# A change to a kernel

A Trainium2 kernel in raw Bass. Each change is traced through the code before it is run; then its result is given, and at the end why.

## The inputs

From the reference program:

~~~python
D_MODEL = 1024
BATCH = 1
SEQ = 256
DEPTH = 2
CHUNK = 64
N_MIXERS = 4
Q_BLOCK = 128
EPS = 1e-6
GMLP_CHUNK = 128
GMLP_WIDTH = 1024
GMLP_GROUPS = 8
GMLP_GROUP_DIM = GMLP_WIDTH // GMLP_GROUPS
DIFF_HEADS = 8
DIFF_HEAD_DIM = 64
DIFF_V_DIM = 2 * DIFF_HEAD_DIM
FOX_HEADS = 16
FOX_HEAD_DIM = 64
RNN_WIDTH = 1280
RNN_BLOCKS = 16
RNN_BLOCK_DIM = RNN_WIDTH // RNN_BLOCKS
RNN_CONV = 4
RGLRU_C = 8.0
D_FF = 2816
FFN_CONV = 3
REL_BUCKETS = 32
REL_MAX_DIST = 128
N_A = (DEPTH - 0 + N_MIXERS - 1) // N_MIXERS
N_B = (DEPTH - 1 + N_MIXERS - 1) // N_MIXERS
N_C = (DEPTH - 2 + N_MIXERS - 1) // N_MIXERS
N_D = (DEPTH - 3 + N_MIXERS - 1) // N_MIXERS
DEPTH_2 = 1
D_MIX = D_MODEL
MLA_HEADS = 8
MLA_NOPE = 64
MLA_ROPE = 32
MLA_V = 64
MLA_Q_RANK = 384
MLA_KV_RANK = 256
ROPE_BASE = 10000.0
MOBA_HEADS = 8
MOBA_HEAD_DIM = 64
MOBA_BLOCK = 256
MOBA_TOPK = 3
FFN_RES = 0.5
NEG_INF = -1e30
D_IN = sum(IN_SPLITS)
D_CAT = MLA_HEADS * MLA_V + MOBA_HEADS * MOBA_HEAD_DIM
def setup_inputs(seed=0):
    out = dict(first_inputs(seed))
    for name, value in second_inputs(seed + 1).items():
        if name != "x":
            out[name + "_2"] = value
    return out
def setup_inputs(seed=0):
    import zlib
    import numpy as np
    out = dict(_drawn_inputs(seed))
    spreads = {}
    factors = {'ffn_conv_b': 4.255,
     'ffn1_norm_2': 8.0,
     'mix_norm_2': 8.0,
     'mla_q_norm_2': 8.0,
     'mla_kv_norm_2': 8.0,
     'ffn2_norm_2': 23.134,
     'final_norm_2': 7.412}
    for name, (base, spread) in spreads.items():
        noise = np.random.default_rng([zlib.crc32(name.encode()), seed]).standard_normal(out[name].shape)
        drawn = base * np.exp(spread * noise) if base else spread * noise
        out[name] = __import__('jax').numpy.asarray(drawn.astype(out[name].dtype))
    for name, factor in factors.items():
        out[name] = (out[name] * factor).astype(out[name].dtype)
    return out
~~~

## The kernel

This version passes the check below. Parts that the changes do not touch are left out, as marked.

~~~python
import math
from contextlib import ExitStack
import concourse.bass as bass
from concourse import mybir
F32 = mybir.dt.float32
F32R = mybir.dt.float32r
I32 = mybir.dt.int32
ALU = mybir.AluOpType
ACT = mybir.ActivationFunctionType
AX_X = mybir.AxisListType.X
P = 128
T = 256
TT = T // P
D = 1024
KT = D // P
FF = 2816
NF = FF // P
W = 1024
RAWS = 5
RING = 8
EPS = 1e-6
NEG = -1.0e30
HEADS = 8
# ... lines 24 to 61 left out
def build_program(nc, io):
    with ExitStack() as ctx:
        def sb(name, shape, dt=F32):
            return ctx.enter_context(nc.sbuf_tensor(name, shape, dt))
        def ps(name, shape):
            return ctx.enter_context(nc.psum_tensor(name, shape, F32))
        def sem(name):
            return ctx.enter_context(nc.semaphore(name))
# ... lines 70 to 76 stand in the diff
        c4h = sb("c4_high", [P, T], F32R)
        c4l = sb("c4_low", [P, T], F32R)
# ... lines 79 to 85 stand in the diff
        otk = sb("otk", [P, 2, TT, P])
        dist = sb("dist", [P, SC])
# ... lines 88 to 92 left out
        ones = sb("ones", [P, P])
        diag = big2[:, 0:TT * P].rearrange("p (t q) -> p t q", t=TT)
        rtc = sb("rtc", [P, 4])
        stdc = sb("stdc", [P, 4])
        eps = sb("eps", [P, 1])
# ... lines 98 to 104 stand in the diff
        lnsd = sb("lnsd", [P, TT])
        lnr = sb("lnr", [P, TT])
# ... lines 107 to 115 left out
        Y = ps("Y", [P, 4, 512])
        G = ps("G", [P, 4, 512])
        Z, PB = G[:, 2, :], G[:, 3, :]
# ... lines 119 to 130 stand in the diff
        wsT = big3[:, 0:D]
# ... lines 132 to 141 stand in the diff
        CR, rkv = facq[:], rkvs[:]
        csum = big2[:, 0:2 * T].rearrange("p (a t) -> p a t", a=2)
        cdiags = big2[:, 2 * T:4 * T].rearrange("p (i c) -> p i c", i=4)
        relw = otk[:].rearrange("p a b c -> p (a b c)")[0:32, 0:HEADS + REL]
        lamp = otk[:, 1, :, 0:DIFF_D]
# ... lines 147 to 149 left out
        def tok(t):
            return slice(t * P, (t + 1) * P)
        def half(c):
            return slice(c * 512, (c + 1) * 512)
# ... lines 154 to 160 left out
        ld = [sem(f"landed{s}") for s in range(RAWS)]
        hi = sem("high_split")
        lo = sem("low_split")
        used = sem("panels_used")
        x_in = [sem(f"x_in{t}") for t in range(TT)]
        xt_in = [sem(f"xT_in{q}") for q in range(4)]
        g0_in, gn_in, gp_in = sem("gain_first_in"), sem("gain_pre_in"), sem("gain_post_in")
        par_in, cst_in, ws_in, rel_in, pos_in, lam_in, out_sem = (
            sem(n) for n in ("par_in", "cst_in", "ws_in", "rel_in", "pos_in", "lam_in", "out_stored"))
        consts = sem("consts_set")
        x0h, x0l, rs0_r, d0_r, r0_ps, r0_r = (
            sem(n) for n in ("x0_high", "x0_low", "rs0_r", "diag0_r", "spread0", "spread0_r"))
        rs7_r = sem("rs7_r")
        fx_ps, fx_r, fx_T = sem("first_two_ps"), sem("first_two_r"), sem("first_two_turned")
        ws_masked, rowsum_r, off_r = sem("ws_masked"), sem("rowsum_r"), sem("off_r")
        relt_ps, relt_r, rel_wr, rel_rd, bias_r = (
            sem(n) for n in ("relt_ps", "relt_r", "rel_written", "rel_read", "bias_r"))
        pos_r, ang_r, sin_r, tab_r, dist_r = (sem(n) for n in ("pos_r", "ang_r", "sin_r", "tables_r", "dist_r"))
# ... lines 179 to 186 stand in the diff
        v_ps, vg_r, mv_s, lnsd_r, vhat_r, u_sc, u_r, m_r, vp_r, s_r = (
            sem(n) for n in ("v_first", "vg_r", "mean_var", "lnsd_r", "vhat_r", "u_scaled", "u_r", "mixed_r", "vp_r", "s_r"))
        ah, al = sem("a_high_r"), sem("a_low_r")
        v_r, qk_r, sc_r, nm_r, ex_r, at_r, T_r, pt_r, pv_r, ov_r, ss_r, ot_r = (
            sem(n) for n in ("v_r", "qk_r", "scores_r", "negmax_r", "exp_r", "attn_r", "turned", "turned_r",
                             "pv_r", "ov_r", "ss_r", "out_turned"))
        ssd_r, on_r = sem("ssd_r"), sem("on_r")
        cu_r, csq_r, csum_r, cms, cstd, cdiag, cbc, ch_r, cl_r, kr_ps, kr_r = (
            sem(n) for n in ("cu_r", "csq_r", "csum_r", "cms", "cstd", "cdiag", "cbc", "ch_r", "cl_r", "kr_ps", "kr_r"))
        kt_rot, cb_r, qu_ps, qt_r, mk_r, mlav_r = (sem(n) for n in ("kt_rot", "cb_r", "qu_ps", "qt_r", "mk_r", "mlav_r"))
        ku_ps = sem("ku_ps")
        dv, pc, ac = sem("vector_chain"), sem("pool_chain"), sem("scalar_chain")
# ... lines 199 to 210 left out
        def seen_turns(a, m):
            return a if a < HEADS else HEADS + 2 * (a - HEADS) + m
        def gate_up(f):
            return G[:, 2 * (f % 2):2 * (f % 2) + 2, :]
        def head_turned(e):
            return (Y if e < 3 else G)[:, e % 2, 0:T]
# ... lines 217 to 223 stand in the diff
            if t == 1 and c == 1:
                return used, STARTS[b]
            return y_done, 3 * (b - 1) + 2 * t + c + 1
        def sixth(b, t, i):
            return 6 * (b - 1) + 3 * t + i + 1
# ... lines 229 to 233 left out
        def _(sp):
            panels = io["panels"]
            def load(n):
                if n >= RAWS:
                    sp.wait_ge(lo, n - RAWS + 1)
                sp.dma_start(raw[:, n % RAWS, :], panels[n]).then_inc(ld[n % RAWS], 16)
            def gains(b):
                if b > 1:
                    sp.wait_ge(xn_r, 6 * (b - 1))
                sp.dma_start(gN[:], io["gains"][G_PRE + b:G_PRE + b + 1, :].to_broadcast([P, D])).then_inc(gn_in, 16)
                if b in POST:
                    if b > 1:
                        sp.wait_ge(h_r, 4 * (b - 1))
                    sp.dma_start(gP[:], io["gains"][G_POST + b - 1:G_POST + b, :].to_broadcast([P, D]))\
                        .then_inc(gp_in, 16)
            def x_part(q):
                sp.dma_start(xT[:, 2 * q:2 * q + 2, :], io["xT"][:, 2 * q:2 * q + 2, :]).then_inc(xt_in[q], 16)
# ... lines 251 to 254 left out
            x_part(2), x_part(3)
            load(4)
# ... lines 257 to 263 stand in the diff
            sp.dma_start(par[:], io["params"]).then_inc(par_in, 16)
            load(8)
            sp.dma_start(bsrow, io["b_s"].to_broadcast([P, D])).then_inc(ws_in, 16)
            load(9)
            sp.dma_start(posi[:, 0:T], io["pos_row"].to_broadcast([P, T])).then_inc(pos_in, 16)
            sp.dma_start(posi[:, T:T + TT], io["pos_col"]).then_inc(pos_in, 16)
            def table_rows(a):
                src = bass.AP(scratch, P - 1 - 16 * a, [[REL - 1, 16], [16 * REL, HEADS], [1, T]])
                sp.dma_start(bias[16 * a:16 * a + 16, :, P:SC], src).then_inc(rel_rd, 16)
            for n in range(10, PANELS):
# ... lines 274 to 276 left out
                if n == FFN0 + 2:
                    sp.wait_ge(vp_r, 2)
                    sp.wait_ge(rel_wr, 16)
                    sp.dma_start(lamrow.rearrange("p a b -> p (a b)"),
                                 io["lam"].to_broadcast([P, 4 * DIFF_D])).then_inc(lam_in, 16)
                if FFN0 + 18 <= n < FFN0 + 50 and (n - FFN0 - 18) % 4 == 0:
                    table_rows((n - FFN0 - 18) // 4)
                if n == MIX + 24:
                    sp.wait_ge(kr_r, 1)
# ... lines 286 to 288 left out
            for t in range(TT):
                for c in range(2):
                    sp.wait_ge((out0_r, out1_r)[c], t + 1)
                    sp.dma_start(io["out"][tok(t), half(c)], xn[:, t, half(c)]).then_inc(out_sem, 16)
            sp.wait_ge(out_sem, 64)
        @block.gpsimd
        def _(pool):
# ... lines 296 to 301 stand in the diff
            pool.dma_start(scratch_ap.rearrange("e (r c) -> e r c", c=REL),
                           relt[:].unsqueeze(1).to_broadcast([HEADS, 16, REL])).then_inc(rel_wr, 16)
            pool.wait_ge(ws_in, 32)
            g.memset(wsT.rearrange("p (g t) -> p g t", g=KT)[64:128, :, 0:64], 0.0).then_inc(ws_masked, 1)
# ... lines 306 to 308 left out
            ang, turn, tmp = posf[:, 0, 0:T], rot[:], krt[:]
# ... lines 310 to 314 left out
            for bits in (6, 15, 24, None):
                part = rest if bits is None else math.floor(rest * 2.0 ** bits) / 2.0 ** bits
# ... lines 317 to 328 left out
            g.tensor_tensor(dist[:], dist[:], cst[:, K_MASK:K_MASK + SC], ALU.subtract).then_inc(dist_r, 1)
# ... lines 330 to 337 left out
            g.tensor_copy(bias[:, :, 0:P], bias[:, :, SC - P:SC]).then_inc(bias_r, 1)
        @block.scalar
        def _(act):
            s = nc.scalar
            made = [0]
            def upto(last):
                for n in range(made[0], min(last, PANELS - 1) + 1):
                    if n >= RING:
                        act.wait_ge(used, n - RING + 1)
                    act.wait_ge(ld[n % RAWS], 16 * (n // RAWS) + 16)
                    s.copy(WH[:, n % RING, :], raw[:, n % RAWS, :]).then_inc(hi, 1)
                    made[0] = n + 1
# ... lines 350 to 353 left out
            def y_square(b, t, c):
                act.wait_ge(*y_there(b, t, c))
                s.activation(sqj[:, t, half(c)], Y[:, 2 * t + c, :], ACT.Square,
                             accum_out=ss1[:, t, c:c + 1]).then_inc(y_sq, 1)
            def y_root(b, t):
                act.wait_ge(y_sq, quarter(b, t, 1))
                act.wait_ge(yb_r, eighth(b, t))
# ... lines 361 to 377 stand in the diff
            def boundary(b, func):
                base = STARTS[b]
                if b in POST:
# ... lines 381 to 386 left out
                    y_square(b, 1, 0), y_square(b, 1, 1)
# ... lines 388 to 395 stand in the diff
                h_rms(b, 1)
# ... lines 397 to 399 left out
            def final_norm():
                for t in range(TT):
                    h_rms(7, t)
                    act.wait_ge(hg_r, t + 1)
                    act.wait_ge(rs7_r, t + 1)
                    s.activation(xn[:, t, half(0)], xn[:, t, half(0)], ACT.Copy, scale=rs2[:, t:t + 1])\
                        .then_inc(out0_r, 1)
            def first_two(ph, base):
                for t in range(TT):
# ... lines 409 to 412 left out
                    s.copy(first2[:, t, :], G[:, t, :]).then_inc(fx_r, 1)
                    upto(base + 7 + t)
            def share(f, base, left):
                seen = base + (FFN_AT["u", f] if f >= 2 else 2 + f)
                todo = min(seen + RING, PANELS - 1) + 1 - made[0]
                upto(made[0] - 1 + -(-todo // left))
            def lows_out(ph, base, f):
                act.wait_ge(used, base + FFN_AT["u", f] + 1)
                s.copy(lows[:, f % 2, :, :], gate_up(f)[:, :, T:2 * T]).then_inc(lw_r, 1)
            def hidden_high(ph, f):
                act.wait_ge(pr, ph * NF + f + 1)
                s.copy(AH[:, f % KT, :], wc[:, f % 2, 1, 0:T]).then_inc(hh, 1)
# ... lines 425 to 433 left out
            def conv_ffn(ph, base):
                def last_tap(f):
# ... lines 436 to 442 left out
                    for m in range(2):
                        c = c0 + 4 * m
                        last = s.activation(wb[:, f % 2, m, 0:T], src[m], ACT.Identity,
                                            bias=par[:, c + 3:c + 4], scale=par[:, c + 2:c + 3])
# ... lines 447 to 483 left out
            def exps(a):
# ... lines 485 to 488 left out
                for m in range(2):
                    s.activation(wb[:, b, m, 0:P], wa[:, b, m, 0:P], ACT.Exp, bias=nm[:, b, m:m + 1],
                                 accum_out=sm[:, b, m:m + 1])
                    last = s.activation(wb[:, b, m, P:SC], wa[:, b, m, P:SC], ACT.Exp, bias=nm[:, b, 2 + m:3 + m],
                                        accum_out=sm[:, b, 2 + m:3 + m])
# ... lines 494 to 576 left out
            def squares_out(e):
                act.wait_ge(ov_r, e + 1)
                for t in range(TT):
                    last = s.activation(rot[:, t * P:(t + 1) * P], otok[:, t, e, :], ACT.Square,
                                        accum_out=ss[:, t, e:e + 1])
# ... lines 582 to 641 left out
            for t in range(TT):
                s.copy(mobaV[:, t, :], G[:, t, :]).then_inc(v_r, 1)
            upto(B + 9)
            for k, (first, last_) in enumerate(((0, 2), (2, 4), (4, 5))):
                act.wait_ge(cu_r, k + 1)
                s.activation(csq[:, first:last_, :], craw[:, first:last_, :], ACT.Square).then_inc(csq_r, 1)
                if k < 2:
                    upto(B + 11 + 2 * k)
            for k in range(5):
                col = (C_QN + k) if k < 3 else (C_KVN + k - 3)
                s.activation(CH[k], craw[:, k, :], ACT.Copy, scale=par[:, col:col + 1]).then_inc(ch_r, 1)
# ... lines 653 to 655 left out
            s.activation(stdc[:, 0:2], Z[:, 4:6], ACT.Sqrt, bias=eps[:], scale=1.0 / Q_RANK)
            s.activation(stdc[:, 2:4], Z[:, 6:8], ACT.Sqrt, bias=eps[:], scale=1.0 / KV_RANK).then_inc(cstd, 1)
# ... lines 658 to 664 stand in the diff
            turned_out(8, 0), turned_out(8, 1)
            upto(B + 19)
# ... lines 667 to 685 left out
            for t in range(TT):
                s.activation(mlaV[:, t, :], G[:, 1 - t, :], ACT.Copy, scale=rtc[:, 2 + t:3 + t]).then_inc(mlav_r, 1)
# ... lines 688 to 705 left out
        def _(dve):
# ... lines 707 to 709 left out
            def upto(last):
                for n in range(made[0], min(last, PANELS - 1) + 1):
                    dve.wait_ge(hi, n + 1)
                    v.tensor_tensor(WL[:, n % RING, :], raw[:, n % RAWS, :], WH[:, n % RING, :].bitcast(F32),
                                    ALU.subtract).then_inc(lo, 1)
                    made[0] = n + 1
            def y_gained(b, t, c):
# ... lines 717 to 719 left out
                v.tensor_tensor(xn[:, t, half(c)], Y[:, 2 * t + c, :], gP[:, half(c)], ALU.mult).then_inc(yg_r, 1)
            def y_half_mean(b, t):
                v.tensor_scalar(bt1[:, t:t + 1], ss1[:, t, 0:1], 1.0 / D, EPS, ALU.mult, ALU.add).then_inc(yb_r, 1)
            def h_add(b, t):
                dve.wait_ge(y_std, eighth(b, t))
                link(v.reciprocal(rs1[:, t:t + 1], sd1[:, t:t + 1]))
                dve.wait_ge(yg_r, quarter(b, t, 1))
                for c in range(2):
                    v.scalar_tensor_tensor(out=h[:, t, half(c)], in0=xn[:, t, half(c)], scalar=rs1[:, t:t + 1],
                                           in1=h[:, t, half(c)], op0=ALU.mult, op1=ALU.add).then_inc(h_r, 1)
            def h_plus_y(b, t):
                for c in range(2):
# ... lines 732 to 740 stand in the diff
                if t == 0:
                    dve.wait_ge(gn_in, 16 * b)
                for k0, n in PARTS:
                    cols = slice(k0 * P, (k0 + n) * P)
                    v.scalar_tensor_tensor(out=xn[:, t, cols], in0=h[:, t, cols], scalar=rs2[:, t:t + 1],
                                           in1=gN[:, cols], op0=ALU.mult, op1=ALU.mult).then_inc(xn_r, 1)
            def x_low(b, t, i):
                dve.wait_ge(xh_r, sixth(b, t, i))
                v.tensor_tensor(x_rows(1, t, i), turned(t, i), x_rows(0, t, i).bitcast(F32), ALU.subtract)\
                    .then_inc(xl_r, 1)
            def boundary(b):
                base = STARTS[b]
                if b in POST:
                    y_gained(b, 0, 0)
# ... lines 755 to 780 stand in the diff
            def final_norm():
                dve.wait_ge(gn_in, 16 * 7)
                for t in range(TT):
# ... lines 784 to 790 stand in the diff
                    v.scalar_tensor_tensor(out=xn[:, t, half(1)], in0=h[:, t, half(1)], scalar=rs2[:, t:t + 1],
                                           in1=gN[:, half(1)], op0=ALU.mult, op1=ALU.mult).then_inc(out1_r, 1)
            def spread(ap, n):
                return ap.unsqueeze(1).to_broadcast([ap.shape[0], n, ap.shape[1]])
            def share(f, base, left):
                seen = base + (FFN_AT["u", f] if f >= 2 else 2 + f)
                todo = min(seen + RING - 1, PANELS - 1) + 1 - made[0]
                upto(made[0] - 1 + -(-todo // left))
# ... lines 799 to 806 left out
            def hidden_low(ph, f):
                dve.wait_ge(hh, ph * NF + f + 1)
                v.tensor_tensor(AL[:, f % KT, :], wc[:, f % 2, 1, 0:T], AH[:, f % KT, :].bitcast(F32), ALU.subtract)\
                    .then_inc(hl, 1)
            def ffn(ph, base, with_conv):
                upto(base + 8)
                if with_conv:
                    conv_ffn(ph, base)
                else:
# ... lines 816 to 822 stand in the diff
                        for m in range(2):
                            c = c0 + 4 * m + k
                            last = v.scalar_tensor_tensor(
                                out=wb[:, f % 2, m, T - n:T], in0=gate_of(f, m)[:, 0:n], scalar=par[:, c:c + 1],
# ... lines 827 to 832 stand in the diff
                    v.tensor_tensor(wc[:, f % 2, 1, 0:T], wc[:, f % 2, 0, 0:T], wb[:, f % 2, 1, 0:T], ALU.mult)\
                        .then_inc(pr, 1)
                for f in range(NF):
# ... lines 836 to 840 left out
                    if f == NF - 1:
# ... lines 842 to 852 stand in the diff
            def swiglu_ffn(ph, base):
                for f in range(NF):
                    if f >= 2:
                        summed(ph, f)
                        share(f, base, 3)
# ... lines 858 to 896 left out
            def x0_low(q):
                for k in (2 * q, 2 * q + 1):
                    dve.wait_ge(x0h, k + 1)
# ... lines 900 to 908 left out
            x0_low(3)
# ... lines 910 to 927 stand in the diff
            v.tensor_copy(posf[:, 0, :], posi)
            v.tensor_copy(posf[:, 1:3, :], posb).then_inc(pos_r, 1)
            upto(10)
            for t in range(TT):
# ... lines 932 to 936 left out
                if t == 0:
                    dve.wait_ge(r0_ps, 1)
                    v.tensor_copy(rkvs[:], Y[:, 1, 0:T]).then_inc(r0_r, 1)
# ... lines 940 to 958 left out
            def scale_u(k):
                dve.wait_ge(used, KT + 2 * k + 2)
# ... lines 961 to 1092 left out
            v.tensor_tensor(csum[:, 0, :], csum[:, 0, :], csq[:, 2, :], ALU.add).then_inc(csum_r, 1)
            for k in range(5):
                dve.wait_ge(ch_r, k + 1)
                col = (C_QN + k) if k < 3 else (C_KVN + k - 3)
                v.scalar_tensor_tensor(out=CL[k], in0=craw[:, k, :], scalar=par[:, col:col + 1],
                                       in1=CH[k].bitcast(F32), op0=ALU.mult, op1=ALU.subtract).then_inc(cl_r, 1)
# ... lines 1099 to 1110 left out
            v.tensor_tensor(krt[ROT:P, :], krt[ROT:P, :], rot[ROT:P, :], ALU.add).then_inc(kr_r, 1)
            dve.wait_ge(cbc, 1)
            v.tensor_tensor(CR, facq[:], PB[:, 0:T], ALU.mult)
            v.tensor_copy(rkv[0:64, :], PB[0:64, T:2 * T]).then_inc(cb_r, 1)
# ... lines 1115 to 1118 left out
            def outs(a):
                dve.wait_ge(pv_r, a + 1)
                dve.wait_ge(at_r, a + 1)
                for m in range(2):
                    for t in range(TT):
                        last = v.tensor_scalar(otk[:, a % 2, t, 64 * m:64 * m + 64],
                                               Z[:, T + t * P + 64 * m:T + t * P + 64 * m + 64],
                                               rs[:, a % 2, 2 * t + m:2 * t + m + 1], None, ALU.mult)
                last.then_inc(ov_r, 1)
# ... lines 1128 to 1134 stand in the diff
                                spread(CR, 2), ALU.mult).then_inc(qt_r, 1)
            def keys(u):
# ... lines 1137 to 1171 left out
            for a in range(12, 16):
# ... lines 1173 to 1178 left out
                outs(a)
                if a < 15:
# ... lines 1181 to 1187 stand in the diff
        @block.tensor
        def _(pe):
            mm = nc.tensor.matmul
            def ready(n):
                pe.wait_ge(lo, n + 1)
# ... lines 1193 to 1201 left out
            def wide_tile(n, out):
                pe.wait_ge(hi, n + 1)
# ... lines 1204 to 1211 left out
            def first_values():
                pe.wait_ge(hi, 1)
# ... lines 1214 to 1223 left out
            def values(b, n, q, out, t):
                ready(n)
                j = n % RING
                for k2 in range(2):
                    k = 2 * q + k2
                    part = sixth(b, t, min(k // 2, 2))
                    if b:
                        pe.wait_ge(xh_r, part)
                    else:
                        pe.wait_ge(x0h, k + 1)
                    hic, loc = WH[:, j, half(k2)], WL[:, j, half(k2)]
                    xh, xl = X2[:, k, 0, tok(t)], X2[:, k, 1, tok(t)]
                    mm(out, xh, hic, start=k == 0, stop=False)
                    mm(out, xh, loc, start=False, stop=False)
                    if b:
                        pe.wait_ge(xl_r, part)
                    else:
# ... lines 1241 to 1246 stand in the diff
                xh, xl = AH[:, slot, tok(t)], AL[:, slot, tok(t)]
                three = ((xh, WH, first, False), (xl, WH, False, False), (xh, WL, False, last))
                if last:
                    for c in range(2):
                        for x, w, start, stop in three:
                            end = mm(Y[:, 2 * t + c, :], x, w[:, j, half(c)], start=start, stop=stop)
                        end.then_inc(used if t == 1 and c == 1 else y_done, 1)
                    return
                for x, w, start, stop in three:
                    for c in range(2):
                        end = mm(Y[:, 2 * t + c, :], x, w[:, j, half(c)], start=start, stop=stop)
                if t == 1:
                    end.then_inc(used, 1)
            def turn_x(b, t, i):
                pe.wait_ge(xn_r, sixth(b, t, i))
# ... lines 1262 to 1264 left out
                last.then_inc(xt_r, 1)
            def tail(b, slots, early, hooks=None, first_at=None):
# ... lines 1267 to 1270 left out
                def part(i, t):
# ... lines 1272 to 1282 left out
                part(last, 1)
                if b < 7:
                    if not early:
                        turn_x(b, 0, 0), turn_x(b, 0, 1)
# ... lines 1287 to 1294 stand in the diff
                    turn_x(b, 1, i)
                for p in range(4):
                    last = values(b, n + p, p, out[1], 1)
# ... lines 1298 to 1309 left out
            def ffn(ph, base, b):
# ... lines 1311 to 1334 left out
                tail(b + 1, [f % KT for f in last], b < 6,
                     {(i, 0): (lambda f=f: hidden_seen(f)) for i, f in enumerate(last)})
            def scores(a):
# ... lines 1338 to 1344 stand in the diff
                    if a < 12:
                        q, k = qk[64 * m:64 * m + 64, b, 0, :], qk[64 * m:64 * m + 64, b, 1, :]
                    else:
                        q, k = qT[:, 2 * (a - 12) + m, :], kT[:, 2 * (a - 12) + m, :]
                    mm(out[:, 0:P], q[:, 0:P], k[:, 0:P], start=True, stop=True)
                    last = mm(out[:, P:SC], q[:, P:T], k[:, :], start=True, stop=True)
                last.then_inc(sc_r, 1)
            def turn(a, m):
                if a < HEADS:
                    pe.wait_ge(at_r, a + 1)
                else:
# ... lines 1356 to 1362 stand in the diff
                    last = nc.tensor.transpose(PB[:, c * P:(c + 1) * P], src[:, c * P:(c + 1) * P], ident)
                last.then_inc(T_r, 1)
            def weigh_values(a, m):
                pe.wait_ge(pt_r, seen_turns(a, m) + 1)
                if a and m == 0:
                    pe.wait_ge(ov_r, a)
                if a < HEADS:
                    at, vals, c0, w = wc[:, a % 2, 1, :], vg[:, :, a * P:(a + 1) * P], 0, P
                else:
                    V, e = (mobaV, 2 * (a - 8) + m) if a < 12 else (mlaV, 2 * (a - 12) + m)
                    at, vals, c0, w = wc[:, a % 2, m, :], V[:, :, e * 64:(e + 1) * 64], 64 * m, 64
                mm(Z[:, T + c0:T + c0 + w], at[:, 0:P], vals[:, 0, :], start=True, stop=True)
                mm(Z[:, T + P + c0:T + P + c0 + w], at[:, P:2 * P], vals[:, 0, :], start=True, stop=False)
                last = mm(Z[:, T + P + c0:T + P + c0 + w], at[:, 2 * P:3 * P], vals[:, 1, :], start=False, stop=True)
# ... lines 1377 to 1382 stand in the diff
                .then_inc(relt_ps, 1)
# ... lines 1384 to 1386 left out
            for t in range(TT):
                last = mm(Y[:, 1, t * P:(t + 1) * P], ones[:], diag[:, t, :], start=True, stop=True)
# ... lines 1389 to 1408 left out
            def gated(k):
                pe.wait_ge(al, k + 1)
# ... lines 1411 to 1487 left out
            def column_sums():
                pe.wait_ge(csum_r, 1)
                for q in range(2):
                    for t in range(TT):
                        c = 4 + 2 * q + t
                        last = mm(Z[:, c:c + 1], csum[:, q, tok(t)], ones[:, 0:1], start=True, stop=True)
                last.then_inc(cms, 1)
                pe.wait_ge(cu_r, 3)
                mm(Y[:, 3, 0:T], cst[:, K_PERM:K_PERM + P], krt[:], start=True, stop=True).then_inc(kr_ps, 1)
            def column_factors():
                pe.wait_ge(cdiag, 1)
# ... lines 1499 to 1513 stand in the diff
                if u < 2:
# ... lines 1515 to 1543 left out
            def mla_v():
# ... lines 1545 to 1547 left out
                for t in range(TT):
                    pe.wait_ge(mk_r, 3 + t)
                    for k in range(2):
                        xh, xl = CH[3 + k][:, tok(t)], CL[3 + k][:, tok(t)]
                        hic, loc = WH[:, j, half(k)], WL[:, j, half(k)]
                        mm(G[:, 1 - t, :], xh, hic, start=k == 0, stop=False)
                        mm(G[:, 1 - t, :], xh, loc, start=False, stop=False)
                        last = mm(G[:, 1 - t, :], xl, hic, start=False, stop=k == 1)
# ... lines 1556 to 1567 stand in the diff
            def out_rows(k):
                out_split(k)
                for t in range(TT):
                    rows(B + 24 + k, (k + 4) % KT, t, k == 0, False)
# ... lines 1572 to 1580 stand in the diff
            mla_q(3), mla_k(0), pair_out(11), mla_k(1)
            pe.wait_ge(mk_r, 1)
            pe.wait_ge(kt_rot, 16)
            scores(12)
            mla_k(2), mla_k(3), mla_v()
            pe.wait_ge(nm_r, 13)
            out_rows(0)
            pe.wait_ge(mlav_r, 2)
            for a in range(12, 15):
                turn(a, 0)
                pe.wait_ge(nm_r, a + 1)
# ... lines 1592 to 1603 stand in the diff
                weigh_values(15, 0)
                pair_out(14)
                weigh_values(15, 1)
            tail(6, [(k + 4) % KT for k in range(4, 8)], True,
                 {(0, 0): lambda: out_split(4),
# ... lines 1609 to 1664 left out
def kernel(**inputs):
# ... lines 1666 to 1708 left out
    io = {k[3:]: nc.dram_tensor(k, v.shape, mybir.dt.from_np(v.dtype), kind="ExternalInput").ap()
          for k, v in arrays.items()}
    io["out"] = nc.dram_tensor("out_y", (T, D), F32, kind="ExternalOutput").ap()
# ... lines 1712 to 1715 left out
~~~

## The check

Each version is built for the chip and then run in the instruction-level simulator with its race detector on. The run must end, and the outputs must be finite and agree with the reference within bounds. A version can fail by a data race, a semaphore race, a deadlock, NaN or inf, wrong values, a read of memory that it has not written, or a refusal by the build. The simulator fills memory that was never written with NaN and refuses most reads of bytes that still belong to an earlier tile.

## Change 1, to the kernel above

~~~diff
--- before.py
+++ after.py
@@ -70,7 +70,7 @@
         raw = sb("raw", [P, RAWS, W])
         WH = sb("w_high", [P, RING, W], F32R)
         WL = sb("w_low", [P, RING, W], F32R)
-        h = sb("h", [P, TT, D])
+        h = sb("h", [P, TT, D + 2])
         X2 = sb("x_parts", [P, KT, 2, T], F32R)
         AH = sb("a_high", [P, KT, T], F32R)
         AL = sb("a_low", [P, KT, T], F32R)
@@ -79,7 +79,7 @@
         gP = sb("gain_post", [P, D])
         gN = sb("gain_pre", [P, D])
         big1 = sb("big1", [P, 2048])
-        big2 = sb("big2", [P, 2048])
+        big2 = sb("big2", [P, 2052])
         big3 = sb("big3", [P, HEADS * SC])
         w3 = sb("w3", [P, 3, 2 * 2 * SC])
         qk = sb("qk", [P, 2, 2, T])
@@ -98,7 +98,7 @@
         junk = sb("junk", [P, 40])
         ss1, ss2 = sb("ss1", [P, TT, 2]), sb("ss2", [P, TT, 2])
         bt1, sd1, rs1 = (sb(n, [P, TT]) for n in ("bt1", "sd1", "rs1"))
-        bt, sd2, rs2 = (sb(n, [P, TT]) for n in ("bt", "sd2", "rs2"))
+        sd2, rs2 = (sb(n, [P, TT]) for n in ("sd2", "rs2"))
         g0 = sb("g0", [P, KT])
         lnst = sb("lnst", [P, TT, 2, 6])
         lnmv = sb("lnmv", [P, TT, 2])
@@ -119,12 +119,13 @@
         ident = cst[:, K_ID:K_ID + P]
         wa, wb, wc = (w3[:, i, :].rearrange("p (a b c) -> p a b c", a=2, b=2) for i in range(3))
         xn = w3[:, 1:3, :].rearrange("p a b -> p (a b)")[:, 0:TT * D].rearrange("p (t d) -> p t d", t=TT)
+        sqx = w3[:, 1:3, :].rearrange("p a b -> p (a b)")[:, 0:TT * (D + 2)].rearrange("p (t d) -> p t d", t=TT)
         posf = w3[:, 0, 0:3 * (T + TT)].rearrange("p (a b) -> p a b", a=3)
         posb = w3[:, 0, 3 * (T + TT):5 * (T + TT)].rearrange("p (a b) -> p a b", a=2).bitcast(I32)
         vg = big1[:].rearrange("p (t c) -> p t c", t=TT)
         sg = big1[:].rearrange("p (k t) -> p k t", k=KT)
-        u8 = big2[:].rearrange("p (k t) -> p k t", k=KT)
-        xT = big2[:].rearrange("p (k t) -> p k t", k=KT)
+        u8 = big2[:, 0:2048].rearrange("p (k t) -> p k t", k=KT)
+        xT = big2[:, 0:2048].rearrange("p (k t) -> p k t", k=KT)
         sqj = big2[:].rearrange("p (t d) -> p t d", t=TT)
         lows = big2[:, 0:4 * T].rearrange("p (f m t) -> p f m t", f=2, m=2)
         first2 = big1[:, 0:2 * 512].rearrange("p (t c) -> p t c", t=TT)
@@ -132,10 +133,10 @@
         off = big3[:, D:2 * D].rearrange("p (g t) -> p g t", g=KT)
         bsrow = big3[:, 2 * D:3 * D]
         bias = big3[:].rearrange("p (e c) -> p e c", e=HEADS)
-        otok = big2[:].rearrange("p (t e d) -> p t e d", t=TT, e=HEADS)
+        otok = big2[:, 0:2048].rearrange("p (t e d) -> p t e d", t=TT, e=HEADS)
         mobaV = big1[:, 0:1024].rearrange("p (t c) -> p t c", t=TT)
         mlaV = big1[:, 1024:2048].rearrange("p (t c) -> p t c", t=TT)
-        qT = big2[:].rearrange("p (e t) -> p e t", e=HEADS)
+        qT = big2[:, 0:2048].rearrange("p (e t) -> p e t", e=HEADS)
         kT = big3[:, 0:2048].rearrange("p (e t) -> p e t", e=HEADS)
         craw = w3[:, 0, 0:5 * T].rearrange("p (k t) -> p k t", k=5)
         csq = w3[:, 1, 0:5 * T].rearrange("p (k t) -> p k t", k=5)
@@ -179,8 +180,8 @@
         lam_s, lam_e = sem("lam_sums"), sem("lam_exp")
         y_done, y_sq, yg_r, yb_r, y_std, h_r = (
             sem(n) for n in ("y_done", "y_squares", "y_gained", "yb_r", "y_std", "h_r"))
-        h_sq0, h_sq1, bt_r, h_std, xn_r, xt_r, xh_r, xl_r, hg_r, out0_r, out1_r = (
-            sem(n) for n in ("h_squares0", "h_squares1", "bt_r", "h_std", "xn_r", "x_turned", "xh_r", "xl_r", "h_gained",
+        h_sq, h_std, xn_r, xt_r, xh_r, xl_r, hg_r, out0_r, out1_r = (
+            sem(n) for n in ("h_squares", "h_std", "xn_r", "x_turned", "xh_r", "xl_r", "h_gained",
                           "out0_r", "out1_r"))
         lw_r, sum_r, tap2, taps, ac_r, pr, hh, hl = (
             sem(n) for n in ("lows_r", "summed", "tap2", "taps_r", "gated", "product", "hid_high", "hid_low"))
@@ -217,7 +218,9 @@
         def score_banks(a):
             if a in (7, 13, 14, 15):
                 return G[:, 0:2, :]
-            return Y[:, 2:4, :] if a < 7 or a in (9, 11) else Y[:, 0:2, :]
+            return Y[:, 2:4, :] if a < 7 else Y[:, 0:2, :]
+        def pair_turned(a):
+            return (Y[:, 2, :] if a < 11 else PB)[:, 0:T]
         def turned_two(f, m):
             return Y[:, 1 + f, m * T:(m + 1) * T]
         def y_there(b, t, c):
@@ -257,7 +260,7 @@
             sp.dma_start(relw, io["rel"]).then_inc(rel_in, 16)
             load(5), load(6)
             for t in range(TT):
-                sp.dma_start(h[:, t, :], io["x"][t]).then_inc(x_in[t], 16)
+                sp.dma_start(h[:, t, 0:D], io["x"][t]).then_inc(x_in[t], 16)
             sp.dma_start(cst[:], io["consts"]).then_inc(cst_in, 16)
             load(7)
             sp.dma_start(wsT, io["w_s"]).then_inc(ws_in, 16)
@@ -296,6 +299,7 @@
             link = linker(pool, pc)
             g = nc.gpsimd
             g.memset(ones[:], 1.0)
+            g.memset(h[:, :, D:D + 1], (EPS * D) ** 0.5)
             g.memset(eps[:], EPS).then_inc(consts, 1)
             pool.wait_ge(consts, 1)
             pool.wait_ge(relt_r, 1)
@@ -361,17 +365,16 @@
                 s.activation(sd1[:, t:t + 1], ss1[:, t, 1:2], ACT.Sqrt, bias=bt1[:, t:t + 1], scale=1.0 / D)\
                     .then_inc(y_std, 1)
             def h_rms(b, t):
-                for c, done in ((0, h_sq0), (1, h_sq1)):
+                for c in range(2):
                     if b:
                         act.wait_ge(h_r, quarter(b, t, c))
                     elif c == 0:
                         act.wait_ge(x_in[t], 16)
-                    s.activation(sqj[:, t, half(c)] if b else xn[:, t, half(c)], h[:, t, half(c)], ACT.Square,
-                                 accum_out=ss2[:, t, c:c + 1]).then_inc(done, 1)
-                act.wait_ge(h_sq1, 2 * b + t + 1)
-                act.wait_ge(bt_r, 2 * b + t + 1)
-                s.activation(sd2[:, t:t + 1], ss2[:, t, 1:2], ACT.Sqrt, bias=bt[:, t:t + 1], scale=1.0 / D)\
-                    .then_inc(h_std, 1)
+                    cols = slice(c * 512, (c + 1) * 512 + c)
+                    s.activation((sqj if b else sqx)[:, t, cols], h[:, t, cols], ACT.Square, scale=D ** -0.5,
+                                 accum_out=ss2[:, t, c:c + 1]).then_inc(h_sq, 1)
+                act.wait_ge(h_sq, 4 * b + 2 * t + 2)
+                s.activation(sd2[:, t:t + 1], ss2[:, t, 1:2], ACT.Sqrt, bias=ss2[:, t, 0:1]).then_inc(h_std, 1)
             def x_high(b, t, i):
                 act.wait_ge(xt_r, sixth(b, t, i))
                 s.copy(x_rows(0, t, i), turned(t, i)).then_inc(xh_r, 1)
@@ -388,8 +391,8 @@
                     y_root(b, 1)
                     x_high(b, 0, 2)
                 else:
+                    upto(base + 2)
                     h_rms(b, 0)
-                    upto(base + 2)
                     x_high(b, 0, 0), x_high(b, 0, 1)
                     upto(base + 3)
                     x_high(b, 0, 2)
@@ -658,7 +661,7 @@
             preload(ACT.Exp)
             def cast(a):
                 act.wait_ge(ot_r, a + 1)
-                s.copy(AH[:, a - 4 if a < 12 else a - 12, :], PB[:, 0:T]).then_inc(ah, 1)
+                s.copy(AH[:, a - 4 if a < 12 else a - 12, :], pair_turned(a)).then_inc(ah, 1)
             exps(8)
             upto(B + 17)
             qk_out(9)
@@ -732,9 +735,6 @@
                     dve.wait_ge(*y_there(b, t, c))
                     v.scalar_tensor_tensor(out=h[:, t, half(c)], in0=Y[:, 2 * t + c, :], scalar=RESIDUAL[b],
                                            in1=h[:, t, half(c)], op0=ALU.mult, op1=ALU.add).then_inc(h_r, 1)
-            def half_mean(b, t):
-                dve.wait_ge(h_sq0, 2 * b + t + 1)
-                v.tensor_scalar(bt[:, t:t + 1], ss2[:, t, 0:1], 1.0 / D, EPS, ALU.mult, ALU.add).then_inc(bt_r, 1)
             def x_normed(b, t):
                 dve.wait_ge(h_std, 2 * b + t + 1)
                 link(v.reciprocal(rs2[:, t:t + 1], sd2[:, t:t + 1]))
@@ -755,26 +755,21 @@
                     y_half_mean(b, 0)
                     y_gained(b, 0, 1)
                     h_add(b, 0)
-                    half_mean(b, 0)
                     upto(base + (3 if b == 1 else 2))
                     x_normed(b, 0)
                     x_low(b, 0, 0), x_low(b, 0, 1)
                     y_gained(b, 1, 0)
                     y_half_mean(b, 1)
                     y_gained(b, 1, 1)
+                    h_add(b, 1)
                     x_low(b, 0, 2)
-                    h_add(b, 1)
-                    half_mean(b, 1)
-                    upto(base + 3)
                 else:
                     h_plus_y(b, 0)
-                    half_mean(b, 0)
+                    upto(base + 2)
                     x_normed(b, 0)
-                    upto(base + 2)
                     x_low(b, 0, 0), x_low(b, 0, 1), x_low(b, 0, 2)
-                    upto(base + 3)
                     h_plus_y(b, 1)
-                    half_mean(b, 1)
+                upto(base + 3)
                 x_normed(b, 1)
                 for i in range(3):
                     x_low(b, 1, i)
@@ -784,7 +779,6 @@
                     h_plus_y(7, t)
                     dve.wait_ge(h_r, quarter(7, t, 1))
                     v.tensor_tensor(xn[:, t, half(0)], h[:, t, half(0)], gN[:, half(0)], ALU.mult).then_inc(hg_r, 1)
-                    half_mean(7, t)
                     dve.wait_ge(h_std, 14 + t + 1)
                     v.reciprocal(rs2[:, t:t + 1], sd2[:, t:t + 1]).then_inc(rs7_r, 1)
                     dve.wait_ge(rs7_r, t + 1)
@@ -816,7 +810,7 @@
                     swiglu_ffn(ph, base)
                 upto(base + 3 * NF + 1)
             def conv_ffn(ph, base):
-                def first_taps(f):
+                def first_taps(f, between=None):
                     dve.wait_ge(tap2, ph * NF + f + 1)
                     c0 = C_CONV + (ph * NF + f) * 8
                     for k, n in ((1, T - 1), (0, T - 2)):
@@ -827,6 +821,8 @@
                                 in1=wb[:, f % 2, m, T - n:T], op0=ALU.mult, op1=ALU.add)
                         if k:
                             link(last)
+                            if between is not None:
+                                between()
                     last.then_inc(taps, 1)
                 def gated_up(f):
                     dve.wait_ge(ac_r, ph * NF + f + 1)
@@ -842,11 +838,13 @@
                         upto(base + 3 * NF - 1)
                     elif f >= 2:
                         share(f, base, 3)
+                    if f == NF - 1:
+                        first_taps(f, lambda: hidden_low(ph, NF - 2))
+                        continue
                     first_taps(f)
                     if f:
                         hidden_low(ph, f - 1)
-                    if f < NF - 1:
-                        share(f, base, 1)
+                    share(f, base, 1)
                 dve.wait_ge(taps, ph * NF + NF)
                 gated_up(NF - 1)
                 hidden_low(ph, NF - 1)
@@ -910,18 +908,13 @@
             upto(5)
             dve.wait_ge(relt_ps, 1)
             v.tensor_copy(relt, Y[0:HEADS, 3, 0:REL]).then_inc(relt_r, 1)
-            upto(7)
-            half_mean(0, 0)
             upto(8)
-            half_mean(0, 1)
             dve.wait_ge(h_std, 2)
             link(v.reciprocal(rs2[:], sd2[:]))
             dve.wait_ge(cst_in, 16)
             for t in range(TT):
                 last = v.tensor_scalar(diag[:, t, :], ident, rs2[:, t:t + 1], None, ALU.mult)
             last.then_inc(rs0_r, 1)
-            upto(7)
-            upto(8)
             dve.wait_ge(pos_in, 32)
             v.tensor_scalar(posb[:, 0, :], posi, 12, None, ALU.arith_shift_right)
             link(v.tensor_scalar(posb[:, 1, :], posi, 4095, None, ALU.bitwise_and))
@@ -1128,7 +1121,7 @@
             def low_out(a):
                 dve.wait_ge(ah, HEADS + a + 1)
                 k = a - 4 if a < 12 else a - 12
-                v.tensor_tensor(AL[:, k, :], PB[:, 0:T], AH[:, k, :].bitcast(F32), ALU.subtract).then_inc(al, 1)
+                v.tensor_tensor(AL[:, k, :], pair_turned(a), AH[:, k, :].bitcast(F32), ALU.subtract).then_inc(al, 1)
             def queries(u):
                 dve.wait_ge(*Q_DONE[u])
                 v.tensor_tensor(qT[:, 2 * u:2 * u + 2, :], G[:, (7 + u) % 2, :].rearrange("p (m t) -> p m t", m=2),
@@ -1181,7 +1174,6 @@
                     weigh(a + 1)
             low_out(15)
             upto(B + 34)
-            upto(B + 35)
             boundary(6)
             ffn(3, FFN3, False)
             final_norm()
@@ -1241,6 +1233,23 @@
                         pe.wait_ge(x0l, k + 1)
                     last = mm(out, xl, hic, start=False, stop=k == KT - 1)
                 return last
+            def last_values(b, n, out, t):
+                part = sixth(b, t, 2)
+                ready(n)
+                pe.wait_ge(xh_r, part)
+                def both(level, W_part, q, last=False):
+                    for k2 in range(2):
+                        k = 2 * q + k2
+                        end = mm(out, X2[:, k, level, tok(t)], W_part[:, (n + q - 2) % RING, half(k2)],
+                                 start=False, stop=last and k2 == 1)
+                    return end
+                both(0, WH, 2), both(0, WL, 2)
+                pe.wait_ge(hi, n + 2)
+                both(0, WH, 3)
+                pe.wait_ge(xl_r, part)
+                both(1, WH, 2), both(1, WH, 3)
+                ready(n + 1)
+                return both(0, WL, 3, True)
             def rows(n, slot, t, first, last):
                 ready(n)
                 j = n % RING
@@ -1287,8 +1296,9 @@
                     turn_x(b, 0, 2)
             def first_four(b, out, done=None):
                 n = STARTS[b]
-                for p in range(4):
-                    last = values(b, n + p, p, out[0], 0)
+                for p in range(2):
+                    values(b, n + p, p, out[0], 0)
+                last = last_values(b, n + 2, out[0], 0)
                 if done is not None:
                     last.then_inc(done, 1)
                 for i in range(3):
@@ -1338,7 +1348,7 @@
                 b = a % 2
                 if a < 12:
                     pe.wait_ge(qk_r, a + 1)
-                if 0 < a < 7:
+                if 0 < a < 7 or 8 < a < 13:
                     pe.wait_ge(nm_r, a)
                 for m in range(2):
                     out = score_banks(a)[:, m, :]
@@ -1356,7 +1366,7 @@
                     pe.wait_ge(ex_r, a + 1)
                 if seen_turns(a, m):
                     pe.wait_ge(pt_r, seen_turns(a, m))
-                if a >= 10 and m == 0:
+                if a >= 12 and m == 0:
                     pe.wait_ge(al, HEADS + (12 if a == 12 else a - 1))
                 src = wc[:, a % 2, 0, :] if a < HEADS else wb[:, a % 2, m, :]
                 for c in range(3):
@@ -1377,6 +1387,12 @@
                 if a < HEADS or m == 1:
                     last.then_inc(pv_r, 1)
             pe.wait_ge(consts, 1)
+            def run_up(n):
+                for _ in range(n):
+                    mm(Y[:, 0, 0:P], ones[:], ones[:], start=True, stop=True)
+            run_up(12)
+            pe.wait_ge(x0h, 1)
+            run_up(4)
             value_panels(0, 0, (0, 1))
             pe.wait_ge(rel_in, 16)
             mm(Y[0:HEADS, 3, 0:REL], relw[:, 0:HEADS], relw[:, HEADS:HEADS + REL], start=True, stop=True)\
@@ -1499,15 +1515,15 @@
                 for t in range(4):
                     last = mm(PB[:, t * P:(t + 1) * P], ones[:], cdiags[:, t, :], start=True, stop=True)
                 last.then_inc(cbc, 1)
-            def moba_pair(j):
+            def moba_pair(j, between=None):
                 if j < 2:
                     pe.wait_ge(v_r, 6 - j)
                 else:
                     pe.wait_ge(qk_r, HEADS + j - 1)
                 for m in range(2):
                     tile_out(B + 10 + 2 * j + m, G[:, (j + 1) % 2, m * T:(m + 1) * T])
-                    if j == 1 and m == 0:
-                        column_factors()
+                    if m == 0 and between is not None:
+                        between()
             def mla_q(u):
                 if u == 0:
                     pe.wait_ge(cl_r, 5)
@@ -1556,12 +1572,12 @@
                 last.then_inc(used, 1)
             def pair_out(a):
                 pe.wait_ge(ov_r, a + 1)
-                if a in (11, 15):
+                if a <= 11 or a == 15:
                     pe.wait_ge(al, HEADS + a)
                 else:
                     pe.wait_ge(pt_r, seen_turns(a + 1, 1) + 1)
                 for t in range(TT):
-                    last = nc.tensor.transpose(PB[:, t * P:(t + 1) * P], otk[:, a % 2, t, :], ident)
+                    last = nc.tensor.transpose(pair_turned(a)[:, t * P:(t + 1) * P], otk[:, a % 2, t, :], ident)
                 last.then_inc(ot_r, 1)
             def out_split(k):
                 pe.wait_ge(al, 2 * HEADS + k + 1)
@@ -1572,9 +1588,11 @@
             moba_pair(0)
             column_sums()
             scores(8)
-            moba_pair(1)
+            moba_pair(1, column_factors)
             pe.wait_ge(cb_r, 1)
-            turn(8, 0), scores(9), turn(8, 1), weigh_values(8, 0), moba_pair(2), weigh_values(8, 1)
+            turn(8, 0)
+            moba_pair(2, lambda: (scores(9), turn(8, 1), weigh_values(8, 0)))
+            weigh_values(8, 1)
             turn(9, 0), scores(10), turn(9, 1), weigh_values(9, 0), pair_out(8), moba_pair(3), weigh_values(9, 1)
             turn(10, 0), scores(11), turn(10, 1), weigh_values(10, 0), pair_out(9), mla_q(0), weigh_values(10, 1)
             turn(11, 0), mla_q(1), turn(11, 1), weigh_values(11, 0), pair_out(10), mla_q(2), weigh_values(11, 1)
@@ -1592,12 +1610,12 @@
                 scores(a + 1)
                 turn(a, 1)
                 weigh_values(a, 0)
+                out_split(a - 11)
+                rows(B + 24 + a - 11, (a - 7) % KT, 0, False, False)
+                weigh_values(a, 1)
                 if a > 12:
                     pair_out(a - 1)
-                if a < 14:
-                    out_rows(a - 11)
-                weigh_values(a, 1)
-            out_rows(3)
+                rows(B + 24 + a - 11, (a - 7) % KT, 1, False, False)
             turn(15, 0)
             def last_pair():
                 turn(15, 1)
~~~

### Trace

1. Hunks in order.
- `h` gains two columns and `big2` four; `bt` is dropped.
- New view `sqx` covers 2052 columns of `w3` rows 1 and 2. `u8`, `xT`, `otok` and `qT` are pinned to `big2[:, 0:2048]`; `sqj` now has row stride 1026.
- `h_sq0`, `h_sq1` and `bt_r` become one `h_sq`.
- `score_banks`: heads 8 to 12 all use Y banks 0 and 1. `pair_turned` is Y bank 2 for a<11, else PB.
- SP loads x into `h[:, t, 0:D]`; Pool memsets `h[:, :, D:D+1]`.
- `h_rms` is rewritten and `half_mean` removed; `upto` calls move in both boundaries.
- `first_taps` gets `between`; `last_values` replaces panels 2 and 3 of `first_four`.
- PE waits in `scores`, `turn` and `pair_out` change; `run_up` is added.
- `moba_pair` takes a hook; the loop over heads 12 to 14 is reordered.

2. Mean of squares. Each half is squared with `scale=D ** -0.5`, giving sums of x²/1024. For c=1 the columns are 512:1025, so column 1024 is included. Its value is (1e-6·1024)^0.5, which contributes exactly 1e-6. Sqrt over `ss2[:, t, 1:2]` with bias `ss2[:, t, 0:1]` is then sqrt(mean+EPS), as before.

3. `h_sq` counts. There are four increments per b. At b=0, t=0 the wait is for 2; at b=3, t=1 for 16; at b=7, t=1 for 32. All increments come from ScalarE squares in queue order, and the wait stands between the accumulator writes and Sqrt's pointer bias. The same-engine dependency is covered.

4. Who writes column 1024 of `h` before the first read? Pool's `g.memset(h[:, :, D:D+1], ...)` stands ahead of the memset of `eps` that increments `consts`. By the Trainium skill's GPSIMD engine reference, an instruction completes only when all eight cores are done, and each core takes its share in order, so `consts` covers the column. SP writes only 0:D, so no DMA overwrites it. Does ScalarE wait on `consts` before `h_rms(0, 0)`? Its prologue and `preload` are left out, so this is not settled. `upto(8)` would also carry it, through `used`, from a PE that waited on `consts`, but only to what ScalarE runs after `upto(8)`.

5. Extents. `w3` rows 1 and 2 hold 2·1536=3072 columns; `sqx` needs 2052 and starts after row 0, where `posf` and `posb` end at 1290. `sqj` row 0 reaches column 1024 and row 1 covers 1026 to 2050, inside 2052. Column 1024 belongs to the later half of `u8`, `otok` and `qT`. It is now written by the t=0 square, which waits on `h_r`, hence on finished Y rows. Those rows needed every gated tile, turned head or score made from these views. Growth is under 40 bytes per partition; the total cannot be formed.

6. Removed `half_mean` waits. Only `h_sq0` was waited on there, and the only consumer was Sqrt. `x_normed` still waits `h_std, 2 * b + t + 1`. At the start, VectorE runs `upto(8)`, then waits `h_std, 2`; dropping the exchange with `bt_r` removes a possible cycle.

7. `upto(base + 2)` before `x_normed(b, 0)` in the non-POST branch. ScalarE needs `used` at base-5, so panel base-6 must be finished without the new x. For b=6, base is B+32 and panel B+26 is finished in the loop at a=13; the tail holds B+28 to B+31. For an FFN the POST branch already ran `upto(base+2)` before `x_normed` with the same PE `ffn`. No cycle appears. The dropped `upto(B + 35)` is panel base+3, made later by `upto(base + 3)`.

8. POST order: `h_add(b, 1)` now precedes `x_low(b, 0, 2)`. It needs `y_std` from `y_root(b, 1)`, which ScalarE runs before `x_high(b, 0, 2)`. PE ends its t=1 rows before `turn_x(b, 0, 2)`. Consistent.

9. `last_values`, n=base+2. `(n + q - 2) % RING` gives panels base+2 and base+3. `ready(n)` covers both parts of the first, `hi, n + 2` the high part of the second, and `ready(n + 1)` its low part. k=4..7 all map to `part` 2, with `xh_r` and `xl_r` waited. The six products equal the old ones, and stop falls on the last. `start=True` came at k=0 in `values`.

10. Scores 8 to 12 in one pair of banks. The new condition waits `nm_r, a` for a=9..12; heads 13 to 15 already reuse one pair behind `nm_r`. Each wait is met already, since `turn(a-1, 0)` waited `ex_r`, which follows the maximum. No new deadlock arises.

11. Y bank 2. `pair_out(8)` waits `al` 16, `pair_out(9)` 17, `pair_out(10)` 18. `low_out(8)` gives 17 and reads after `cast` through `ah`, so both readers are done before the next write. `pair_out(11)` waits 19, which frees bank 2 before `out_rows(0)` starts there. PB now sees pairs only from 11, and `turn(12, 0)` waits `al` 20. The former turn waits at 10 and 11 protected PB from pairs 8 and 9, now elsewhere. Whether `mla_k` writes bank 2 is left out.

12. `moba_pair(2, ...)`: its first tile runs ahead of `scores(9)`. It waits `qk_r` 9, freeing G bank 1. ScalarE makes B+14 in `upto(B + 15)` before `qk_out(8)`. The matching VectorE line is left out.

13. Loop a=12..14. The rows use panels B+25, B+26, B+27 and slots 5, 6, 7; `out_split` waits `al` 18, 19, 20. Each panel runs t=0, then t=1, and increments `used` once. `pair_out(a-1)` still waits for the copy of turn (a,1), and `turn(a+1, 0)` waits `al` 8+a, its low part. At a=14 the t=0 rows precede `weigh_values(14, 1)`; `al` 20 was already waited by `turn(12, 0)`.

14. `first_taps(NF-1, between)`. `hidden_low(NF-2)` waits `hh`, whose producer waits `pr` of f=20. It now precedes the `taps` increment of f=21. A cycle exists only if ScalarE waits that `taps` before `hidden_high(20)`; that order is left out. The linked tap finished before the hook, and the hook touches other buffers.

15. `run_up`: `ones` is ready by `consts`; Y bank 0 is then restarted with `start=True` at k=0. `x0h` 1 does not depend on PE.

16. Weighing. Every printed count closes. The riskiest new access is ScalarE's read of `h` column 1024 at b=0, covered by the `eps` memset's `.then_inc(consts, 1)` if ScalarE waits on it. The bank 2 reuse is closed by `pe.wait_ge(al, HEADS + a)`. No printed fault is met, so the version is expected to pass, with left-out orders as the remaining risk.

Verdict before the run: it passes the check (chance of passing: 74 in 100).

### Result

The version passed the check.

## Why change 1 passed

A near version failed with a data race:

~~~text
PsumBankConflict: PSUM bank conflict (core 0): PE WRITE(G) and the earlier Activation READ(G) both use PSUM bank 6, partitions 0-31, and nothing orders them: the earlier instruction is Activation instruction #815 and engine PE is only synchronized with Activation instructions through #814.
Prior Instruction I-2666 : ACT TensorCopy wait:S[out_turned]>=9 out=[dt.float32r@a_high_set+1024:[[2048, 128], [1, 256]]] in=[dt.float32@G_set+1024:[[2048, 128], [1, 256]]]  update:S[a_high_r]++1
[cut]
~~~

From that version to this one (the hunks that bear on the fault; one other is left out):

~~~diff
--- before.py
+++ after.py
@@ -219,5 +219,7 @@
             if a in (7, 13, 14, 15):
                 return G[:, 0:2, :]
-            return Y[:, 2:4, :] if a < 7 or a in (9, 11) else Y[:, 0:2, :]
+            return Y[:, 2:4, :] if a < 7 else Y[:, 0:2, :]
+        def pair_turned(a):
+            return (Y[:, 2, :] if a < 11 else PB)[:, 0:T]
         def turned_two(f, m):
             return Y[:, 1 + f, m * T:(m + 1) * T]
@@ -660,5 +662,5 @@
             def cast(a):
                 act.wait_ge(ot_r, a + 1)
-                s.copy(AH[:, a - 4 if a < 12 else a - 12, :], Z[:, 0:T]).then_inc(ah, 1)
+                s.copy(AH[:, a - 4 if a < 12 else a - 12, :], pair_turned(a)).then_inc(ah, 1)
             exps(8)
             upto(B + 17)
@@ -1120,5 +1122,5 @@
                 dve.wait_ge(ah, HEADS + a + 1)
                 k = a - 4 if a < 12 else a - 12
-                v.tensor_tensor(AL[:, k, :], Z[:, 0:T], AH[:, k, :].bitcast(F32), ALU.subtract).then_inc(al, 1)
+                v.tensor_tensor(AL[:, k, :], pair_turned(a), AH[:, k, :].bitcast(F32), ALU.subtract).then_inc(al, 1)
             def queries(u):
                 dve.wait_ge(*Q_DONE[u])
@@ -1347,5 +1349,5 @@
                 if a < 12:
                     pe.wait_ge(qk_r, a + 1)
-                if 0 < a < 7:
+                if 0 < a < 7 or 8 < a < 13:
                     pe.wait_ge(nm_r, a)
                 for m in range(2):
@@ -1365,4 +1367,6 @@
                 if seen_turns(a, m):
                     pe.wait_ge(pt_r, seen_turns(a, m))
+                if a >= 12 and m == 0:
+                    pe.wait_ge(al, HEADS + (12 if a == 12 else a - 1))
                 src = wc[:, a % 2, 0, :] if a < HEADS else wb[:, a % 2, m, :]
                 for c in range(3):
@@ -1569,7 +1573,10 @@
             def pair_out(a):
                 pe.wait_ge(ov_r, a + 1)
-                pe.wait_ge(al, HEADS + a)
+                if a <= 11 or a == 15:
+                    pe.wait_ge(al, HEADS + a)
+                else:
+                    pe.wait_ge(pt_r, seen_turns(a + 1, 1) + 1)
                 for t in range(TT):
-                    last = nc.tensor.transpose(Z[:, t * P:(t + 1) * P], otk[:, a % 2, t, :], ident)
+                    last = nc.tensor.transpose(pair_turned(a)[:, t * P:(t + 1) * P], otk[:, a % 2, t, :], ident)
                 last.then_inc(ot_r, 1)
             def out_split(k):
~~~

The easiest place to break is where the turned output of each pair lands in PSUM. The near version put it in `Z[:, 0:T]`. `Z` is `G[:, 2, :]`, the bank the message calls 6, and `weigh_values` writes `Z` from column T on.

The named reader waits `out_turned` >= 9, so it is `cast(8)`. The message names no PE instruction. Likely it is in `weigh_values(9, 1)`, the first `Z` write issued after `pair_out(8)`. With m=1 it waits only on `pt_r`. The next wait on `al`, 17, comes in `pair_out(9)`. Disjoint columns do not help: the message orders by bank, and the Trainium skill's PSUM page says a PE write against a ScalarE read collides per bank and quadrant, on the chip too.

Here `return (Y[:, 2, :] if a < 11 else PB)[:, 0:T]` keeps `cast` and `low_out` out of `Z`. Reuse of Y bank 2 is held by `pe.wait_ge(al, HEADS + a)`: `low_out(a - 1)` raises `al` to exactly that. Scores 9 and 11 left banks 2 and 3, and `nm_r` orders banks 0 and 1. For PB, `turn(12, 0)` waits `al` 20, and later turns wait HEADS+a-1. Those turns cover pairs 11 to 13.

The trace in hindsight. The forecast was right. Step 11 decided it, with steps 10 and 13: `al` 17 and 18 free Y bank 2 for pairs 9 and 10, `al` 19 in `pair_out(11)` frees it for `out_rows(0)`, and `al` 20 frees PB at `turn(12, 0)`; all recount correctly. Step 11 did not say that `weigh_values` shares one bank across all of `Z`, the hazard the near version met.

Step 4 (a ScalarE wait on `consts`), step 11 (where `mla_k` writes), step 12 (VectorE's split of panel B+14), step 14 (ScalarE's order around `taps`) and step 15 (`x0h` independent of PE) rested on left-out lines. The pass shows that none of these failed in the simulator; the chip itself is not run.

To carry over. When a small PSUM result moves to another bank, list every engine's accesses to that whole bank, other columns included, and find the wait that orders each writer after the previous readers.
